# A change to a kernel

A Trainium2 kernel in Tile for eight cores. Each change is traced through the code before it is run; then its result is given, and at the end why.

## The inputs

From the reference program:

~~~python
D_MODEL = 1024
BATCH = 1
SEQ = 256
DEPTH = 1
HEAD_DIM = 64
N_HEADS_NA = 8
N_HEADS_DIL = 8
D_NA = N_HEADS_NA * HEAD_DIM
D_DIL = N_HEADS_DIL * HEAD_DIM
D_MIX = D_NA + D_DIL
GRID_W = 64
NA_ROWS_MAX = 8
NA_COLS = 16
DIL_CONFIGS = ((128, 1), (512, 4), (2048, 16))
Q_BLOCK = 128
PEER_HEADS = 8
PEER_NKEYS = 128
PEER_N = PEER_NKEYS * PEER_NKEYS
PEER_DKEY = 256
PEER_TOPK = 16
PEER_TOKEN_BLOCK = 128
EPS = 1e-6
kernel_name = "hybrid_na_dilated_peer_block"
_drawn_inputs = setup_float32
def setup_float32(seed: int = 0) -> dict:
    key = jax.random.key(0)
    ks = jax.random.split(key, 16)
    f32 = jnp.float32
    L, D = DEPTH, D_MODEL
    def nrm(k, shape, std):
        return jax.random.normal(k, shape, f32) * std
    return {
        "x": nrm(ks[0], (BATCH, SEQ, D), 1.0),
        "c": nrm(ks[1], (BATCH, D), 1.0),
        "ada_w": nrm(ks[2], (L, D, 6 * D), 0.5 * D ** -0.5),
        "ada_b": nrm(ks[3], (L, 6 * D), 0.01),
        "norm1_g": 1.0 + nrm(ks[4], (L, D), 0.02),
        "w_in": nrm(ks[5], (L, D, 3 * D_MIX), D ** -0.5),
        "na_rpb": nrm(ks[6], (L, N_HEADS_NA, 2 * NA_ROWS_MAX - 1, 2 * NA_COLS - 1), 0.1),
        "out_norm_na_g": 1.0 + nrm(ks[7], (L, D_NA), 0.02),
        "out_norm_dil_g": 1.0 + nrm(ks[8], (L, D_DIL), 0.02),
        "w_out": nrm(ks[9], (L, D_MIX, D), D_MIX ** -0.5),
        "norm2_g": 1.0 + nrm(ks[10], (L, D), 0.02),
        "peer_wq": nrm(ks[11], (L, D, PEER_HEADS * PEER_DKEY), D ** -0.5),
        "peer_subkeys": nrm(ks[12], (L, 2, PEER_NKEYS, PEER_DKEY // 2), (PEER_DKEY // 2) ** -0.5),
        "peer_u": nrm(ks[13], (L, PEER_N, D), D ** -0.5),
        "peer_v": nrm(ks[14], (L, PEER_N, D), 1.0),
        "final_g": 1.0 + nrm(ks[15], (D,), 0.02),
    }
def setup_float32(seed=0):
    import zlib
    import numpy as np
    out = dict(_drawn_inputs(seed))
    spreads = {}
    factors = {'norm1_g': 4.169,
     'na_rpb': 2.865,
     'out_norm_na_g': 69.623,
     'out_norm_dil_g': 71.765,
     'final_g': 23.04,
     'norm2_g': 17.964}
    for name, (base, spread) in spreads.items():
        noise = np.random.default_rng([zlib.crc32(name.encode()), seed]).standard_normal(out[name].shape)
        drawn = base * np.exp(spread * noise) if base else spread * noise
        out[name] = __import__('jax').numpy.asarray(drawn.astype(out[name].dtype))
    for name, factor in factors.items():
        out[name] = (out[name] * factor).astype(out[name].dtype)
    return out
def setup_inputs():
    return {k: jnp.asarray(v).astype(jnp.bfloat16) for k, v in setup_float32(0).items()}
~~~

## The kernel

This version passes the check below. Parts that the changes do not touch are left out, as marked.

~~~python
from contextlib import ExitStack
import numpy as np
import ml_dtypes
import concourse.bass as bass
import concourse.tile as tile
from concourse import mybir
F32 = mybir.dt.float32
F16 = mybir.dt.float16
BF16 = mybir.dt.bfloat16
I32 = mybir.dt.int32
U16 = mybir.dt.uint16
AF = mybir.ActivationFunctionType
OP = mybir.AluOpType
AX = mybir.AxisListType
GROUPS = [list(range(8))]
# ... lines 16 to 29 left out
def _bias_table():
# ... lines 31 to 33 left out
    mult = (dist <= 64) * 1.0 + (dist % 4 == 0) + (dist % 16 == 0)
    logm = np.where(mult > 0, np.log(np.maximum(mult, 1e-9)), NEG)
# ... lines 36 to 43 left out
    me = np.broadcast_to(np.eye(8).astype(bf).view(np.uint16)[:, None, :], (8, 128, 8))
    return np.ascontiguousarray(np.concatenate([dil, na, me], axis=2)).reshape(1024, 584)
def kernel(tc, ins, outs):
    nc = tc.nc
    tbias = nc.inline_tensor(_bias_table(), name="tab_bias")
    out = outs[0]
    pid = nc.partition_id()
    v, s, g, pe, sy = nc.vector, nc.scalar, nc.gpsimd, nc.tensor, nc.sync
    ET = mybir.EngineType
    def after(inst, dep, why="bulk load behind an exchange"):
        tc.add_manual_dep(inst.ins, dep.ins.name,
                          mybir.DependencyInfo(mybir.DependencyClass.Sync, mybir.DependencyReason.DATA), reason=why)
        return inst
    with ExitStack() as st:
        cst = st.enter_context(tc.sbuf_pool(name="cst", bufs=1))
        big = st.enter_context(tc.sbuf_pool(name="big", bufs=1))
        wk = st.enter_context(tc.sbuf_pool(name="wk", bufs=1))
        rot = st.enter_context(tc.sbuf_pool(name="rot", bufs=2))
        upl = st.enter_context(tc.sbuf_pool(name="upl", bufs=5))
        pst = st.enter_context(tc.psum_pool(name="pst", bufs=2))
        psm = st.enter_context(tc.psum_pool(name="psm", bufs=2))
        psg = st.enter_context(tc.psum_pool(name="psg", bufs=2))
        st.enter_context(tc.manual_schedule(engines={ET.PE, ET.Activation, ET.DVE, ET.SP}))
        def exchange(dst, src, ready_behind, **pat):
            with tc.collective(replica_groups=GROUPS, shared_outs=[dst], sems=1) as cc:
                for signal in cc.barrier_signals:
                    tc.add_manual_dep(signal, ready_behind.ins.name, mybir.DependencyInfo(
                        mybir.DependencyClass.Sync, mybir.DependencyReason.DATA), reason="apart from the transposes")
                (recv,) = cc.sems
                inc = cc.remote_dma_broadcast_einops(dst, src, remote_sem=recv, **pat)
                cc.wait_inc(recv, inc, acquire=[dst])
        def exchanges(items):
            with tc.collective(replica_groups=GROUPS, shared_outs=[i[0] for i in items], sems=len(items)) as cc:
                incs = [cc.remote_dma_broadcast_einops(d, x, remote_sem=sem, **pat)
# ... lines 78 to 83 stand in the diff
        sy.dma_start(out=xa[:, 0, :], in_=ins["x"][0][0:128, :])
        s.dma_start(out=ct[:], in_=ins["c"].rearrange("o p -> p o"))
        s.preload_act_table_set("natural_log_exp_and_others")
        adaw = big.tile([128, 6144], BF16, name="adaw", tag="adaw")
        adsrc = ins["ada_w"][0]
        sy.dma_start(out=adaw[:, 0:2048], in_=adsrc[:, 0:2048])
        sy.dma_start(out=xa[:, 1, :], in_=ins["x"][0][128:256, :])
        vrow = cst.tile([56, 128], BF16, name="vrow")
        sy.dma_start(out=vrow[0:48, :], in_=ins["ada_b"].rearrange("o (k p) -> (o k) p", p=128))
        sy.dma_start(out=vrow[48:56, :], in_=ins["norm1_g"].rearrange("o (k p) -> (o k) p", p=128))
        win = big.tile([128, 8, 6, 64], BF16, name="win", tag="r3")
        wsrc = ins["w_in"].rearrange("o (k p) (c n) -> p (o k) c n", p=128, n=512)
        def load_win_b(a, b, k0, k1):
            return sy.dma_start(out=win[:, k0:k1, 2 * a + b, :], in_=wsrc[:, k0:k1, 3 * b + a, bass.ds(pid * 64, 64)])
        def load_win(a):
            for b in range(2):
                load_win_b(a, b, 0, 8)
        load_win_b(0, 0, 0, 8)
        load_win_b(0, 1, 0, 6)
        dif = cst.tile([128, 128], I32, name="dif")
        g.iota(dif[:], pattern=[[1, 128]], base=0, channel_multiplier=-1)
        sumi = cst.tile([128, 128], I32, name="sumi")
        g.iota(sumi[:], pattern=[[1, 128]], base=0, channel_multiplier=1)
        par = cst.tile([16, 128], I32, name="par")
        g.iota(par[:], pattern=[[0, 128]], base=0, channel_multiplier=1)
        zero = cst.tile([128, 256], BF16, name="zero")
        v.memset(zero[:], 0.0)
        def warm(n, pool=psg, tag="g"):
            wp = pool.tile([128, 256], F32, name="wp", tag=tag)
            for _ in range(n):
                pe.matmul(wp[:], lhsT=zero[:, 0:128], rhs=zero[:], start=True, stop=True)
        warm(6)
        identb = cst.tile([128, 128], BF16, name="identb")
        v.tensor_scalar(out=identb[:], in0=dif[:], scalar1=0, scalar2=None, op0=OP.is_equal)
        ident16 = cst.tile([128, 128], F16, name="ident16")
# ... lines 119 to 123 left out
        ident64 = cst.tile([128, 128], F16, name="ident64")
        v.tensor_scalar(out=ident64[:], in0=ident16[:], scalar1=DIL_SCALE, scalar2=None, op0=OP.mult)
# ... lines 126 to 133 left out
        code = cst.tile([128, 78], I32, name="code")
# ... lines 135 to 137 left out
        iotaA = cst.tile([128, 16, 16], F16, name="iotaA")
# ... lines 139 to 154 left out
        v.tensor_scalar(out=sg[:], in0=ct[:], scalar1=-1.0, scalar2=80.0, op0=OP.mult, op1=OP.min)
        def rpow(dst, ss):
            t = rot.tile(list(ss.shape), F32, name="lnt")
            s.activation(out=t[:], in_=ss, func=AF.Ln, bias=epst[0:ss.shape[0], :])
            s.activation(out=dst, in_=t[:], func=AF.Exp, scale=-0.5)
# ... lines 160 to 163 left out
        warm(6, pst, "t")
# ... lines 165 to 167 left out
        diag = wk.tile([128, 2, 128], F16, name="diag")
        def modulate(lo, n, act=False):
            ps = psm.tile([128, n], F32, name="mps", tag="m")
            for f in range(n):
                fc = 128 * (lo + f)
                last = pe.matmul(ps[:, f:f + 1], lhsT=adaw[:, fc:fc + 128], rhs=sc16[:], start=True, stop=True)
            mine = wk.tile([128, n], F32, name="mymod%d" % lo)
            s.activation(out=mine[:], in_=ps[:], func=AF.Copy) if act else v.tensor_copy(out=mine[:], in_=ps[:])
            got = last
            parts = wk.tile([128, 8, n], F32, name="mod8_%d" % lo)
            return got, parts, (parts[:], mine[:], dict(repeat="R p f -> S p R f"))
# ... lines 179 to 182 left out
        def mod_sum(dst, parts, lo, n):
            v.tensor_reduce(out=dst, in_=parts[:].rearrange("p r f -> p f r"), axis=AX.X, op=OP.add)
            return v.tensor_tensor(out=dst, in0=dst, in1=vec[:, lo:lo + n], op=OP.add)
        junk = big.tile([128, 2, 1024], BF16, name="junk", tag="wout")
        sc16 = cst.tile([128, 1], F16, name="sc16")
        def silu():
# ... lines 189 to 191 left out
            v.tensor_tensor(out=sc16[:], in0=sg[:], in1=ct[:], op=OP.mult)
        def squares(b):
            s.activation(out=junk[:, b, 0:512], in_=xa[:, b, 0:512], func=AF.Square, accum_out=ssx[:, b, 0:1])
            v.scalar_tensor_tensor(out=junk[:, b, 512:1024], in0=xa[:, b, 512:1024], scalar=1.0, in1=xa[:, b, 512:1024],
                                   op0=OP.mult, op1=OP.mult, accum_out=ssx[:, b, 1:2])
            if b == 0:
                silu()
            v.tensor_scalar(out=ss1[:, b:b + 1], in0=ssx[:, b, 1:2], scalar1=1.0 / 1024, scalar2=EPS, op0=OP.mult, op1=OP.add)
            s.activation(out=ss1[:, b:b + 1], in_=ssx[:, b, 0:1], func=AF.Ln, bias=ss1[:, b:b + 1], scale=1.0 / 1024)
            s.activation(out=r0[:, b:b + 1], in_=ss1[:, b:b + 1], func=AF.Exp, scale=-0.5)
        def diagonal(b):
            v.tensor_scalar(out=diag[:, b, :], in0=identb[:], scalar1=r0[:, b:b + 1], scalar2=None, op0=OP.mult)
        CK = range(8)
        xTp = [(psm if j % 2 == 0 else psg).tile([128, 2, 256], F32, name="xTp%d" % j, tag="s" if j % 2 == 0 else "g")
# ... lines 206 to 212 left out
        got_my, parts1, m_exchange = modulate(0, 16)
        exchanges([m_exchange])
        squares(1)
        vec = cst.tile([128, 72], F32, name="vec")
        vps = pst.tile([128, 56], BF16, name="vps", tag="t")
# ... lines 218 to 226 left out
        v.scalar_tensor_tensor(out=A1[:], in0=modA[:, 8:16], scalar=1.0, in1=vec[:, 48:56], op0=OP.add, op1=OP.mult)
# ... lines 228 to 231 left out
        after(load_win_b(0, 1, 6, 8), got_my)
        load_win(1)
        sy.dma_start(out=rpb[:], in_=bass.AP(rh.tensor, 4 * 31 - 48, [[1, 64], [31, 7], [1, 64]]))
        bias = big.tile([128, 584], U16, name="bias", tag="bias")
        sy.dma_start(out=bias[:], in_=tbias[bass.ds(pid * 128, 128), :])
        load_win(2)
        dilb = bias[:, 0:512].bitcast(F16).rearrange("p (b k) -> p b k", b=2)
# ... lines 239 to 244 left out
        hT = big.tile([128, 8, 256], F16, name="hT", tag="r2")
        for k in CK:
            i = xTp[k // 2][:, k % 2, :]
            if (k // 2) % 2 == 0:
                hT_inst = v.tensor_scalar(out=hT[:, k, :], in0=i, scalar1=A1[:, k:k + 1], scalar2=modA[:, k:k + 1],
                                          op0=OP.mult, op1=OP.add)
            else:
                s.activation(out=hT[:, k, :], in_=i, func=AF.Identity, scale=A1[:, k:k + 1], bias=modA[:, k:k + 1])
        iotaT = cst.tile([128, 128, 16], F16, name="iotaT")
        iota_inst = g.iota(iotaT[:], pattern=[[1, 128], [0, 16]], base=0, channel_multiplier=0,
               allow_small_or_imprecise_dtypes=True)
        tc.add_manual_dep(iota_inst.ins, hT_inst.ins.name,
                          mybir.DependencyInfo(mybir.DependencyClass.NoSync, mybir.DependencyReason.DATA),
                          reason="not ahead of the exchanges")
        sps = [[(psm if h == 0 else psg).tile([128, 256], F32, name="sp%d%d" % (h, b), tag="s" if h == 0 else "g")
                for b in range(2)] for h in range(2)]
        pps = [psm.tile([128, 256], F32, name="pp%d" % j, tag="m") for j in range(2)]
        qk = [wk.tile([128, 256], F16, name="qk%d" % j) for j in range(2)]
        vv = wk.tile([128, 2, 128], F16, name="vv")
        oT = wk.tile([128, 256], F16, name="oT")
# ... lines 265 to 268 left out
        v_evac = [pst.tile([128, 128], F32, name="ppv", tag="t") for _ in range(2)]
# ... lines 270 to 278 left out
        s.activation(out=qk[0][:], in_=pps[0][:], func=AF.Copy, scale=0.125)
# ... lines 280 to 283 left out
        for b in range(2):
            for half in range(2):
                lo = 3 - 2 * b - half
                pe.matmul(sps[0][b][64 * half:64 * half + 64, :], lhsT=flip[0:64, 0:64],
# ... lines 288 to 295 left out
        for h in (1, 0):
            for b in range(2):
                mx = wk.tile([128, 1], F32, name="mx%d%d" % (h, b))
                v.tensor_reduce(out=mx[:], in_=sps[h][b][:], axis=AX.X, op=OP.max, negate=True)
                p = wk.tile([128, 256], F16, name="p%d%d" % (h, b))
# ... lines 301 to 305 left out
        def scale_p(h, b):
            p = ps_[h, b]
            v.tensor_scalar(out=p[:], in0=p[:], scalar1=sms[h, b][:], scalar2=None, op0=OP.mult)
# ... lines 309 to 318 left out
        for b in range(2):
            s.activation(out=vv[:, b, :], in_=v_evac[b][:], func=AF.Copy)
        ptp1 = psm.tile([128, 2, 2, 128], F16, name="ptp1", tag="m")
        ptp0 = [(psm, psg)[b].tile([128, 2, 128], F16, name="ptp0%d" % b, tag="mg"[b]) for b in range(2)]
        mod2 = psg.tile([128, 24], F32, name="mps", tag="g")
# ... lines 324 to 327 left out
        pTs = [wk.tile([128, 2, 2, 128], F16, name="pT%d" % h) for h in range(2)]
        s.activation(out=pTs[1][:], in_=ptp1[:], func=AF.Copy)
# ... lines 330 to 332 left out
        s.activation(out=mine_b[:], in_=mod2[:], func=AF.Copy)
        parts2 = wk.tile([128, 8, 24], F32, name="mod8_16")
        m2_exchange = (parts2[:], mine_b[:], dict(repeat="R p f -> S p R f"))
# ... lines 336 to 342 left out
        v.tensor_scalar(out=oT[:], in0=ops[:], scalar1=ogf[:], scalar2=None, op0=OP.mult)
        vx = pst.tile([128, 272], BF16, name="vx", tag="t")
# ... lines 345 to 349 left out
        s.activation(out=vec[:, 56:72], in_=vx[:, 0:16], func=AF.Copy)
        xcT = wk.tile([128, 256], BF16, name="xcT")
        s.activation(out=xcT[:], in_=vx[:, 16:272], func=AF.Copy)
        warm(2, pst, "t")
# ... lines 354 to 357 left out
        oall = big.tile([128, 8, 256], F16, name="oall", tag="r0")
        ss16 = wk.tile([16, 256], BF16, name="ss16")
        exchanges([m2_exchange] + [(oall[64 * h:64 * h + 64], oT[64 * h:64 * h + 64, :],
                                    dict(repeat="R (a b) f -> S (R a) b f", sizes=dict(a=8))) for h in range(2)] + [
                   (ss16[:], ssb[:], dict(repeat="R p f -> S (R p) f"))])
        skT = cst.tile([128, 2, 128], BF16, name="skT")
        skp = psm.tile([128, 2, 128], BF16, name="skp", tag="s")
        for j in range(2):
            pe.transpose(skp[:, j, :], subk[:, j, :], identb[:])
        v.tensor_copy(out=skT[:].rearrange("p q (m j) -> p j q m", j=2), in_=skp[:].rearrange("p j (q m) -> p j q m", q=2))
        Uq = [upl.tile([128, 4, 1024], BF16, name="uq") for _ in range(2)]
        us = ins["peer_u"].rearrange("o (a b) d -> a (o b) d", a=128)
        vs = ins["peer_v"].rearrange("o (a b) d -> a (o b) d", a=128)
        bulk = []
        def load_rows(dst, src, il, dep=None, c0=0, c1=1024):
            d = sy.dma_start(out=dst[:, il % 4, c0:c1], in_=src[:, bass.ds(pid * 16 + il, 1), c0:c1])
            if dep is not None:
                after(d, dep)
            if len(bulk) >= 3 and c1 != 256:
                after(d, bulk[-3], "paced bulk load")
            bulk.append(d)
        wq = big.tile([128, 8, 256], BF16, name="wq", tag="wq")
        for il in range(6):
            load_rows(Uq[il // 4], us, il, got_o if il == 3 else None)
        sy.dma_start(out=wq[:], in_=ins["peer_wq"].rearrange("o (k p) n -> p (o k) n", p=128))
        UT = big.tile([128, 16, 8, 128], BF16, name="UT")
        gl = big.tile([128, 16, 256], F16, name="gl")
        done_t = [0]
        Vq = []
        def load_v():
            del bulk[:]
            Vq.extend(upl.tile([128, 4, 1024], BF16, name="uq") for _ in range(4))
            for c0, n in ((0, 512), (512, 256), (768, 256)):
                for il in range(0, 16, 1024 // n):
                    d = sy.dma_start(out=Vq[il // 4][:, il % 4:il % 4 + 1024 // n, c0:c0 + n],
# ... lines 393 to 399 stand in the diff
        uts = []
        def u_transposes_pe(il, halves=(0, 1)):
            done_t[0] = il + halves[-1]
            for hf in halves:
                pool, tag = (psg, "g") if wide[0] and il % 2 else (pst, "t")
                ut = pool.tile([128, 4, 128], BF16, name="ut", tag=tag)
                for c in range(4):
                    cc_ = 4 * hf + c
                    pe.transpose(ut[:, c, :], Uq[il // 4][:, il % 4, 128 * cc_:128 * cc_ + 128], identb[:])
                uts.append((il, hf, ut))
        def u_evac(ev):
            for e in ev:
                il, hf, ut = uts.pop(0)
                if e == "v":
                    v.tensor_copy(out=UT[:, il, 4 * hf:4 * hf + 4, :], in_=ut[:])
                else:
                    s.activation(out=UT[:, il, 4 * hf:4 * hf + 4, :], in_=ut[:], func=AF.Copy)
        def u_transposes(ev, upto):
            while done_t[0] < upto:
                u_transposes_pe(done_t[0])
                u_evac(ev)
        u_transposes("ss", 1)
        modB = cst.tile([128, 24], F32, name="modB")
        mod_sum(modB[:], parts2, 16, 24)
        G1, SH2, SC2 = modB[:, 0:8], modB[:, 8:16], modB[:, 16:24]
        mine2 = wk.tile([128, 2, 8], F32, name="mine2")
        A2 = mine2[:, 1, :]
        v.scalar_tensor_tensor(out=A2, in0=SC2, scalar=1.0, in1=vec[:, 56:64], op0=OP.add, op1=OP.mult)
        v.tensor_copy(out=mine2[:, 0, :], in_=G1)
        v.tensor_tensor(out=mine2[:], in0=mine2[:], in1=myhot.unsqueeze(1).broadcast_to([128, 2, 8]), op=OP.mult)
        own2 = cst.tile([128, 2], F32, name="own2")
        v.tensor_reduce(out=own2[:], in_=mine2[:], axis=AX.X, op=OP.add)
        h2n = wk.tile([128, 8, 264], F16, name="h2n")
        v.tensor_copy(out=h2n[:, :, 256], in_=SH2)
        u_transposes("vv", 2)
        dG = wk.tile([128, 128], F16, name="dG")
        v.tensor_scalar(out=dG[:], in0=ident16[:], scalar1=own2[:, 0:1], scalar2=None, op0=OP.mult)
# ... lines 437 to 441 left out
        for k in range(8):
            for h in range(2):
                sl = slice(64 * h, 64 * h + 64)
                pe.matmul(yps[h][:], lhsT=wcol[sl, k, :], rhs=oall[sl, k, :], start=(k == 0), stop=(k == 7))
# ... lines 446 to 452 left out
        tw = [wk.tile([128, 256], F16, name="tw%d" % h) for h in range(2)]
        for h in range(2):
            v.tensor_tensor(out=tw[h][:], in0=yps[h][:], in1=r1[h][:], op=OP.mult)
        pe.matmul(x2p[:], lhsT=identb[:], rhs=xcT[:], start=True, stop=False)
        u_transposes_pe(2)
        for h in range(2):
            pe.matmul(x2p[:], lhsT=dG[:], rhs=tw[h][:], start=False, stop=(h == 1))
        u_evac("sv")
        h2o = wk.tile([128, 256], F16, name="h2o")
        sq2 = wk.tile([128, 256], BF16, name="sq2")
        s.activation(out=h2o[:], in_=x2p[:], func=AF.Copy, scale=own2[:, 1:2])
        s.activation(out=sq2[:], in_=x2p[:], func=AF.Square)
        u_transposes_pe(3)
        u_transposes_pe(4)
        ss2p = psm.tile([1, 256], F32, name="ss2p", tag="m")
        pe.matmul(ss2p[:], lhsT=ones[:, 0:1], rhs=sq2[:], start=True, stop=True)
        u_evac("vv")
        v.tensor_copy(out=x2[:], in_=x2p[:])
        ss2b = wk.tile([1, 256], BF16, name="ss2b")
        got_h = v.tensor_copy(out=ss2b[:], in_=ss2p[:])
        u_evac("ss")
        u_transposes_pe(5)
        qbp = psm.tile([128, 2], F32, name="qbp", tag="s")
        for q in range(2):
            for c in range(8):
                pe.matmul(qbp[:, q:q + 1], lhsT=wq[:, c, 128 * q:128 * q + 128], rhs=h2n[:, c, 256:257],
                          start=(c == 0), stop=(c == 7))
        u_evac("vv")
        qb = cst.tile([128, 2], F32, name="qb")
        v.tensor_copy(out=qb[:], in_=qbp[:])
        warm(3, psm, "s")
        h2T = big.tile([128, 8, 256], F16, name="h2T", tag="r1")
        ss8 = wk.tile([8, 256], BF16, name="ss8")
        xnew = wk.tile([128, 8, 32], F32, name="xnew")
        exchanges([(h2T[:], h2o[:], dict(repeat="R p f -> S p R f")),
                   (ss8[:], ss2b[:], dict(repeat="R p f -> S (R p) f")),
                   (xnew[:], x2[:], dict(rearrange="R p (S t) -> S p R t"))])
        transposed = []
# ... lines 491 to 496 stand in the diff
            ap_ = psm.tile([128, 257], F32, name="ap", tag="m")
            for c in range(8):
                pe.matmul(ap_[:], lhsT=UT[:, il, c, :], rhs=h2n[:, c, 0:257], start=(c == 0), stop=(c == 7))
            ub = rot.tile([128, 1], F32, name="ub")
            s.activation(out=ub[:], in_=ap_[:, 256:257], func=AF.Copy)
            s.activation(out=gl[:, il, :], in_=ap_[:, 0:256], func=AF.Gelu, bias=ub[:])
        load_v()
        r2 = wk.tile([128, 256], F16, name="r2")
        r2p = psm.tile([128, 256], F32, name="r2p", tag="m")
        pe.matmul(r2p[:], lhsT=one8[:], rhs=ss8[:], start=True, stop=True)
        rpow(r2[:], r2p[:])
        s.preload_act_table_set("gelu_and_others")
        qT = wk.tile([128, 2, 256], F16, name="qT")
        qf = wk.tile([128, 2, 256], F32, name="qf", tag="w2b")
# ... lines 511 to 519 stand in the diff
            o = qT[:, q, :].rearrange("p (h r t) -> p r h t", h=2, r=8)
# ... lines 521 to 527 stand in the diff
                pe.matmul(scp[:, q, b, :], lhsT=qT[:, q, 128 * b:128 * b + 128], rhs=skT[:, q, :], start=True, stop=True)
        ge = wk.tile([128, 2, 16], F32, name="ge")
        def route():
            scs = wk.tile([128, 4, 128], I32, name="scs", tag="w2c")
            v.scalar_tensor_tensor(out=scs[:], in0=scp[:].rearrange("p q b n -> p (q b) n").bitcast(I32), scalar=-128,
                                   in1=iota7[:].unsqueeze(1).broadcast_to([128, 4, 128]),
                                   op0=OP.bitwise_and, op1=OP.bitwise_or)
            top = wk.tile([128, 2, 2, 16], F32, name="top")
            topf = top[:].rearrange("p q b a -> p (q b) a")
            x0 = scs[:].bitcast(F32)
            x1 = wk.tile([128, 4, 128], F32, name="x1", tag="w2a")
            for i in range(4):
                v.max(out=topf[:, i, 0:8], in_=x0[:, i, :])
            for i in range(4):
                v.match_replace(out=x1[:, i, :], in_to_replace=topf[:, i, 0:8], in_values=x0[:, i, :], imm_value=-3.0e38)
            for i in range(4):
                v.max(out=topf[:, i, 8:16], in_=x1[:, i, :])
            tix = wk.tile([128, 4, 16], I32, name="tix")
            v.tensor_scalar(out=tix[:], in0=topf.bitcast(I32), scalar1=127, scalar2=None, op0=OP.bitwise_and)
            tixb = wk.tile([128, 4, 16, 16], F16, name="tixb", tag="w2d")
            g.tensor_copy(out=tixb[:], in_=tix[:].unsqueeze(3).broadcast_to([128, 4, 16, 16]))
            cand = wk.tile([128, 2, 78], F32, name="cand")
            for (o, a0, na, nb) in ((0, 0, 2, 16), (32, 2, 2, 5), (42, 4, 12, 3)):
                v.tensor_tensor(out=cand[:, :, o:o + na * nb].rearrange("p b (x y) -> p b x y", y=nb),
                                in0=top[:, 0, :, a0:a0 + na].unsqueeze(3).broadcast_to([128, 2, na, nb]),
                                in1=top[:, 1, :, 0:nb].unsqueeze(2).broadcast_to([128, 2, na, nb]), op=OP.add)
            ci = cand[:].bitcast(I32)
            v.scalar_tensor_tensor(out=ci, in0=ci, scalar=-256, in1=code[:].unsqueeze(1).broadcast_to([128, 2, 78]),
                                   op0=OP.bitwise_and, op1=OP.bitwise_or)
            best = wk.tile([128, 2, 16], F32, name="best")
            c1 = wk.tile([128, 2, 78], F32, name="c1")
            for b in range(2):
                v.max(out=best[:, b, 0:8], in_=cand[:, b])
            for b in range(2):
# ... lines 562 to 569 left out
            v.tensor_scalar(out=pa[:, 1], in0=bi, scalar1=15, scalar2=None, op0=OP.bitwise_and)
            paf = wk.tile([128, 4, 16], F16, name="paf")
            v.tensor_copy(out=paf[:], in_=pa[:].rearrange("p q b j -> p (q b) j"))
            gd = wk.tile([128, 2, 16], F32, name="gd")
            return paf, gd, tixb
        identf = wk.tile([128, 128], F32, name="identf")
        def route2(paf, gd, tixb):
            v.tensor_scalar(out=gd[:], in0=ge[:], scalar1=-1.0, scalar2=1.0, op0=OP.mult, op1=OP.add)
            eq = wk.tile([128, 4, 16, 16], F16, name="eq", tag="w2b")
            v.tensor_tensor(out=eq[:], in0=paf[:].unsqueeze(2).broadcast_to([128, 4, 16, 16]),
                            in1=iotaA[:].unsqueeze(1).broadcast_to([128, 4, 16, 16]), op=OP.is_equal)
            late = v.reciprocal(out=gd[:], in_=gd[:])
            v.tensor_tensor(out=eq[:], in0=eq[:], in1=tixb[:], op=OP.mult)
            v.scalar_tensor_tensor(out=ge[:], in0=ge[:], scalar=1.0, in1=gd[:], op0=OP.add, op1=OP.mult)
            v.tensor_tensor(out=eq[:, :, 0:8], in0=eq[:, :, 0:8], in1=eq[:, :, 8:16], op=OP.add)
            gz = wk.tile([128, 2], F32, name="gz")
            v.tensor_reduce(out=gz[:], in_=ge[:], axis=AX.X, op=OP.add)
            v.tensor_tensor(out=eq[:, :, 0:4], in0=eq[:, :, 0:4], in1=eq[:, :, 4:8], op=OP.add)
            v.reciprocal(out=gz[:], in_=gz[:])
            v.tensor_tensor(out=eq[:, :, 0:2], in0=eq[:, :, 0:2], in1=eq[:, :, 2:4], op=OP.add)
            pk = wk.tile([128, 2, 3, 16], F16, name="pk")
            v.tensor_copy(out=identf[:], in_=identb[:])
            v.tensor_tensor(out=pk[:, :, 2, :], in0=ge[:], in1=gz[:].unsqueeze(2).broadcast_to([128, 2, 16]), op=OP.mult)
            v.tensor_tensor(out=pk[:, :, 0:2, :].rearrange("p b q j -> p q b j"),
                            in0=eq[:, :, 0].rearrange("p (q b) j -> p q b j", b=2),
                            in1=eq[:, :, 1].rearrange("p (q b) j -> p q b j", b=2), op=OP.add)
            return pk, late
        def send_route(pk, behind):
            pkp = psg.tile([48, 256], F16, name="pkp", tag="g")
            for b in range(2):
                pe.transpose(pkp[:, 128 * b:128 * b + 128], pk[:, b].rearrange("p a b -> p (a b)"), ident16[:])
            pks = wk.tile([48, 8, 2, 16], F16, name="pks")
            got_route = v.tensor_copy(out=pks[:], in_=pkp[:].rearrange("p (b s t) -> p s b t", b=2, s=8))
# ... lines 603 to 609 stand in the diff
        el = wk.tile([128, 16, 32], F16, name="el")
        lo = wk.tile([128, 32], F16, name="lo")
        hi = wk.tile([128, 32], F16, name="hi")
        def one_hots(b, rt):
            if b == 0:
                v.tensor_scalar(out=hi[:], in0=rt[:, 1, :], scalar1=16392.5, scalar2=None, op0=OP.add)
                v.scalar_tensor_tensor(out=lo[:], in0=rt[:, 1, :], scalar=16400.0, in1=hi[:], op0=OP.add, op1=OP.subtract)
            sl = slice(16 * b, 16 * b + 16)
            v.scalar_tensor_tensor(out=eh[:, :, sl], in0=iotaT[:, 0:128:16, :], scalar=16400.0,
                                   in1=hi[:, sl].unsqueeze(1).broadcast_to([128, 8, 16]), op0=OP.add, op1=OP.is_equal)
            v.tensor_tensor(out=el[:, :, sl], in0=lo[:, sl].unsqueeze(1).broadcast_to([128, 16, 16]),
# ... lines 621 to 695 stand in the diff
                self.name, self.t0, self.n = name, t0, n
                self.xg = wk.tile([128, 2, n, 4], BF16, name="xg" + name)
                self.sq = {} if name == "a" else wk.tile([128, 8, n, 4], BF16, name="sqf" + name)
                self.cs = psg.tile([4 * n, 1], F32, name="cs" + name, tag="g")
                self.where = (pool, tag)
            def multiply(self, a, b, c0, c1, ev, then={}):
                n, w = c1 - c0, b - a
                nm = "%s_%d_%d" % (self.name, a, c0)
                ypart = wk.tile([128, 8, n, w], BF16, name="ypart" + nm)
                for c in range(c0, c1):
                    yp = psm.tile([128, 8 * w], F32, name="yp", tag="ms"[c // 2 % 2])
                    for il in range(16):
                        pe.matmul(yp[:], lhsT=Vq[il // 4][:, il % 4, 128 * c:128 * c + 128],
                                  rhs=Wv[:, il, :, a // 16, a % 16:a % 16 + w], start=(il == 0), stop=(il == 15))
                    src = yp[:].rearrange("p (s t) -> p s t", t=w)
                    if ev[c - c0] == "s":
                        s.activation(out=ypart[:, :, c - c0, :], in_=src, func=AF.Copy, scale=G2[:, c:c + 1])
                    else:
                        v.tensor_scalar(out=ypart[:, :, c - c0, :], in0=src, scalar1=G2[:, c:c + 1], scalar2=None,
                                        op0=OP.mult)
                    if c in then:
                        then[c]()
                return send(ypart[:].rearrange("p s c t -> p (s c t)"), rearrange="R p (S f) -> S p R f")
            def residual(self, a, b, c0, c1):
                self.ysum = psm.tile([128, (b - a) * (c1 - c0)], F32, name="ysum", tag="m")
                pe.matmul(self.ysum[:], lhsT=identf[:], rhs=xnew[:, c0:c1, a:b], start=True, stop=False)
            def finish(self, a, b, c0, c1, yall, on_pe, between=None):
                n, w, sl, tl = c1 - c0, b - a, slice(c0, c1), slice(a - self.t0, b - self.t0)
                if on_pe:
                    for r in range(8):
                        pe.matmul(self.ysum[:], lhsT=identb[:], rhs=yall[:, r, :], start=False, stop=(r == 7))
                    x3 = self.ysum[:].rearrange("p (c t) -> p c t", t=w)
                else:
# ... lines 729 to 733 left out
                    v.tensor_tensor(out=x3, in0=x3, in1=xnew[:, sl, a:b], op=OP.add)
# ... lines 735 to 738 left out
                else:
                    s.activation(out=self.sq[:, sl, tl, :], in_=x3.unsqueeze(3).broadcast_to([128, n, w, 4]), func=AF.Square)
                gf = vec[:, 64 + c0:64 + c1].unsqueeze(2).broadcast_to([128, n, w])
                pair = lambda ap: ap.rearrange("p (k q) t -> p k q t", q=2)
                v.tensor_tensor(out=self.xg[:, :, tl, c0 // 2:c1 // 2].rearrange("p q t k -> p k q t"), in0=pair(x3),
                                in1=gf.rearrange("p (k q) t -> p k q t", q=2), op=OP.mult)
            def sums(self, c0, c1):
                for c in range(c0, c1):
                    pe.matmul(self.cs[:], lhsT=self.sq[:, c].rearrange("p t k -> p (t k)"),
                              rhs=ones[:, 0:1], start=(c == 0), stop=(c == 7))
            def fold(self, a, c0):
                sq = self.sq[a, c0]
                w = sq.shape[2]
                self.sq[a, c0] = wk.tile([128, w], F32, name="sqs%d_%d" % (a, c0))
                v.tensor_reduce(out=self.sq[a, c0][:], in_=sq[:].rearrange("p c t -> p t c"), axis=AX.X, op=OP.add)
            def folded(self):
                n = self.n
                self.both = both = wk.tile([128, n, 4], BF16, name="sqboth")
                spread = lambda t: t[:].unsqueeze(2).broadcast_to([128, t.shape[1], 4])
                v.tensor_tensor(out=both[:, 0:16], in0=spread(self.sq[0, 0]), in1=spread(self.sq[0, 4]), op=OP.add)
                v.tensor_copy(out=both[:, 16:n], in_=spread(self.sq[16, 0]))
            def folded_sums(self):
                pe.matmul(self.cs[:], lhsT=self.both[:].rearrange("p t k -> p (t k)"), rhs=ones[:, 0:1], start=True, stop=True)
            def flips(self):
                pool, tag = self.where
                self.fp = [pool.tile([4 * self.n, 128], BF16, name="fp%s%d" % (self.name, q), tag=tag) for q in range(2)]
                for q in range(2):
                    pe.transpose(self.fp[q][:], self.xg[:, q].rearrange("p t k -> p (t k)"), identb[:])
            def norm(self):
                self.r3 = wk.tile([4 * self.n, 1], F32, name="r3_" + self.name)
                rpow(self.r3[:], self.cs[:])
            def store(self):
                fo = wk.tile([4 * self.n, 256], BF16, name="fo" + self.name)
                v.tensor_scalar(out=fo[:, 0:128], in0=self.fp[0][:], scalar1=self.r3[:], scalar2=None, op0=OP.mult)
                s.activation(out=fo[:, 128:256], in_=self.fp[1][:], func=AF.Copy, scale=self.r3[:])
                self.fall = send(fo[:], repeat="R p f -> S p R f")
            def write(self, eng):
# ... lines 776 to 784 stand in the diff
                                             5: lambda: A.finish(0, 16, 4, 8, yb, False), 6: lambda: A.fold(0, 4)})
        yd = B.multiply(CUT, 32, 0, 6, "ssssss", {3: lambda: A.finish(16, CUT, 0, 8, yc, False),
                                                 4: lambda: (A.fold(16, 0), A.folded())})
        yf = B.multiply(CUT, 32, 6, 8, "sv")
        A.folded_sums()
        A.norm()
        A.flips()
        B.residual(CUT, 32, 6, 8)
        B.finish(CUT, 32, 0, 6, yd, False, A.store)
        B.finish(CUT, 32, 6, 8, yf, True)
        B.sums(0, 6)
        B.sums(6, 8)
# ... lines 797 to 802 stand in the diff
~~~

## The check

Each version is built for the chip and then run in the instruction-level simulator with its race detector on. The run must end, and the outputs must be finite and agree with the reference within bounds. A version can fail by a data race, a semaphore race, a deadlock, NaN or inf, wrong values, a read of memory that it has not written, or a refusal by the build. The simulator fills memory that was never written with NaN and refuses most reads of bytes that still belong to an earlier tile. Tile gives a tile its slot at its first write; tiles of one tag take their slots in the order in which the code first writes them, while other ready work may be reordered; a deadlock over slots is found when the kernel is built.

## Change 1, to the kernel above

~~~diff
--- before.py
+++ after.py
@@ -78,6 +78,15 @@
                         for (d, x, pat), sem in zip(items, cc.sems)]
                 for (d, x, pat), sem, inc in zip(items, cc.sems, incs):
                     cc.wait_inc(sem, inc, acquire=[d])
+        def open_sends(lands):
+            held = ExitStack()
+            cc = held.enter_context(tc.collective(replica_groups=GROUPS, shared_outs=lands, sems=len(lands)))
+            slots = list(cc.sems)
+            def send(dst, src, **pat):
+                sem = slots.pop(0)
+                inc = cc.remote_dma_broadcast_einops(dst, src, remote_sem=sem, **pat)
+                cc.wait_inc(sem, inc, acquire=[dst])
+            return held, slots, send
         ct = cst.tile([128, 1], BF16, name="ct")
         subk = cst.tile([128, 2, 128], BF16, name="subk")
         xa = big.tile([128, 2, 1024], BF16, name="xa", tag="r1")
@@ -393,7 +402,7 @@
                                      in_=vs[:, bass.ds(pid * 16 + il, 1024 // n), c0:c0 + n])
                     if len(bulk) == 1:
                         after(d, transposed[-1])
-                    elif len(bulk) in (6, 7, 8, 9):
+                    elif len(bulk) in (5, 6, 7, 12, 13, 14, 15):
                         after(d, bulk[-3], "paced bulk load")
                     bulk.append(d)
         wide = [True]
@@ -491,6 +500,8 @@
         for il, n in ((6, 2), (8, 4), (12, 4)):
             d = sy.dma_start_transpose(out=UT[:, il:il + n].rearrange("p i c e -> p (i c) e"),
                                        in_=us[:, bass.ds(pid * 16 + il, n), :].rearrange("a i d -> a (i d)"))
+            if il == 6:
+                after(d, got_h)
             transposed.append(d)
         sy.dma_start(out=adaw[:, 5120:6144], in_=adsrc[:, 5120:6144])
         def a_block(il):
@@ -511,9 +522,10 @@
         def normalise(eng, c0, c1):
             eng.tensor_tensor(out=h2n[:, c0:c1, 0:256], in0=h2T[:, c0:c1, :],
                               in1=r2[:].unsqueeze(1).broadcast_to([128, c1 - c0, 256]), op=OP.mult)
-        normalise(g, 5, 8)
+        normalise(g, 6, 8)
+        normalise(v, 0, 3)
+        normalise(v, 3, 6)
         for q in range(2):
-            normalise(v, q, q + 1)
             pp = psm.tile([128, 256], F32, name="pq", tag="s")
             for c in range(8):
                 pe.matmul(pp[:], lhsT=wq[:, c, 128 * q:128 * q + 128], rhs=h2T[:, c, :], start=(c == 0), stop=(c == 7))
@@ -521,7 +533,7 @@
             v.tensor_tensor(out=qf[:, q, :], in0=pp[:], in1=r2[:], op=OP.mult)
             v.tensor_scalar(out=o, in0=qf[:, q, :].rearrange("p (r h t) -> p r h t", h=2, t=16), scalar1=qb[:, q:q + 1],
                             scalar2=None, op0=OP.add)
-        normalise(v, 2, 5)
+        a_block(0)
         scp = psm.tile([128, 2, 2, 128], F32, name="scp", tag="s")
         for q in range(2):
             for b in range(2):
@@ -603,7 +615,7 @@
             rt = wk.tile([128, 3, 32], F16, name="rt")
             exchange(rt[:], pks[:].rearrange("p s b t -> p (s b t)"), behind,
                      rearrange="R (k j) (S t) -> S (R j) k t", sizes=dict(k=3))
-            after(bulk[3], got_route)
+            after(bulk[2], got_route)
             return rt
         ohs = big.tile([128, 2, 2, 128, 16], F16, name="ohs", tag="wout")
         eh = wk.tile([128, 8, 32], F16, name="eh")
@@ -621,75 +633,77 @@
                             in1=iotaA[:], op=OP.is_equal)
             v.tensor_tensor(out=eh[:, :, sl], in0=eh[:, :, sl],
                             in1=rt[:, 2, sl].unsqueeze(1).broadcast_to([128, 8, 16]), op=OP.mult)
-            for t0 in (0, 8):
+            one_hots_half(b, rt, 0)
+        def one_hots_half(b, rt, half):
+            for t0 in (8 * half,):
                 sl, ts = slice(16 * b + t0, 16 * b + t0 + 8), slice(t0, t0 + 8)
                 v.tensor_tensor(out=ohs[:, b, 0, :, ts], in0=rt[:, 0, sl].unsqueeze(1).broadcast_to([128, 128, 8]),
                                 in1=iotaT[:, :, ts], op=OP.is_equal)
                 v.tensor_tensor(out=ohs[:, b, 1, :, ts].rearrange("p (h l) t -> p h l t", l=16),
                                 in0=eh[:, :, sl].unsqueeze(2).broadcast_to([128, 8, 16, 8]),
                                 in1=el[:, :, sl].unsqueeze(1).broadcast_to([128, 8, 16, 8]), op=OP.mult)
-        gss = [big.tile([128, 128, 16], F16, name="gs%d" % b, tag="r%d" % b) for b in range(2)]
-        def gate_matrix(b, tqs, ev):
-            gs = gss[b]
-            for tq in tqs:
-                pool, tag = ((psg, "g"), (pst, "t"))[tq // 2]
+        gss = [big.tile([128, 2, 128, 8], F16, name="gs%d" % b, tag="r%d" % b) for b in range(2)]
+        grs = [big.tile([128, 2, 8, 16, 8], F16, name="gr%d" % b, tag="r%d" % (2 + b)) for b in range(2)]
+        def gate_matrix(b, half, send_gates):
+            gs, gr = gss[b][:, half], grs[b][:, half]
+            for q in range(2):
+                pool, tag = ((psg, "g"), (pst, "t"))[half]
                 gp = pool.tile([128, 4, 128], F32, name="gp", tag=tag)
                 for tl in range(4):
-                    t = 4 * tq + tl
+                    t = 8 * half + 4 * q + tl
                     pe.matmul(gp[:, tl, :], lhsT=ohs[:, b, 0, :, t], rhs=ohs[:, b, 1, :, t], start=True, stop=True)
-                o, i = gs[:, :, 4 * tq:4 * tq + 4], gp[:].rearrange("p t x -> p x t")
-                last = v.tensor_copy(out=o, in_=i) if ev[tq] == "v" else s.activation(out=o, in_=i, func=AF.Copy)
-            if 3 not in tqs:
-                return None
-            after(bulk[10 + 3 * b], last)
-            gr = big.tile([128, 8, 16, 16], F16, name="gr%d" % b, tag="r%d" % (2 + b))
-            exchanges([m3_exchange][b:] + [(gr[:].rearrange("p r i t -> p r (i t)"), gs[:].rearrange("p x t -> p (x t)"),
-                                            dict(rearrange="R p (S f) -> S p R f"))])
-            return gr
+                last = s.activation(out=gs[:, :, 4 * q:4 * q + 4], in_=gp[:].rearrange("p t x -> p x t"), func=AF.Copy)
+            if b == 0 and half:
+                after(bulk[8], last)
+            send_gates(gr.rearrange("p r i t -> p r (i t)"), gs.rearrange("p x t -> p (x t)"),
+                       rearrange="R p (S f) -> S p R f")
         W = big.tile([128, 16, 256], F16, name="W")
         Wv = W[:].rearrange("p i (r h t) -> p i r h t", h=2, t=16)
         glv = gl[:].rearrange("p i (r h t) -> p i r h t", h=2, t=16)
-        def weigh(iq, b, gr):
-            sl = slice(4 * iq, 4 * iq + 4)
-            v.tensor_tensor(out=Wv[:, sl, :, b, :], in0=gr[:, :, sl, :].rearrange("p r i t -> p i r t"),
-                            in1=glv[:, sl, :, b, :], op=OP.mult)
+        def weigh(b, half):
+            for iq in range(4):
+                sl, ts = slice(4 * iq, 4 * iq + 4), slice(8 * half, 8 * half + 8)
+                v.tensor_tensor(out=Wv[:, sl, :, b, ts], in0=grs[b][:, half, :, sl, :].rearrange("p r i t -> p i r t"),
+                                in1=glv[:, sl, :, b, ts], op=OP.mult)
         parts_r = route()
-        for il in range(3):
+        for il in range(1, 4):
             a_block(il)
-        a_block(3)
+        for il in range(4, 7):
+            a_block(il)
         s.activation(out=ge[:], in_=ge[:], func=AF.Tanh, scale=0.5)
         pk, behind = route2(*parts_r)
-        for il in range(4, 9):
+        for il in range(7, 10):
             a_block(il)
         rts = send_route(pk, behind)
+        _, parts3, m3_exchange = modulate(40, 8, True)
+        gate_lands = [parts3[:]] + [grs[b][:, h] for b in range(2) for h in range(2)]
+        gate_sends, gate_slots, send_gates = open_sends(gate_lands)
+        send_gates(*m3_exchange[:2], **m3_exchange[2])
         one_hots(0, rts)
+        one_hots_half(0, rts, 1)
+        for il in range(10, 14):
+            a_block(il)
+        gate_matrix(0, 0, send_gates)
+        a_block(14)
+        gate_matrix(0, 1, send_gates)
         one_hots(1, rts)
-        for il in range(9, 13):
-            a_block(il)
-        _, parts3, m3_exchange = modulate(40, 8, True)
-        gr0 = gate_matrix(0, (0, 1, 2, 3), "ssss")
-        a_block(13)
-        a_block(14)
         G2 = cst.tile([128, 8], F32, name="G2")
         mod_sum(G2[:], parts3, 40, 8)
-        gate_matrix(1, (0, 1), "ssss")
         a_block(15)
-        for iq in range(4):
-            weigh(iq, 0, gr0)
-        gr1 = gate_matrix(1, (2, 3), "ssss")
+        weigh(0, 0)
+        weigh(0, 1)
+        gate_matrix(1, 0, send_gates)
+        one_hots_half(1, rts, 1)
         s.preload_act_table_set("natural_log_exp_and_others")
         CUT = 24
         lands = [wk.tile([128, 8, n], BF16, name="yall%d" % n_) for n_, n in enumerate((64, 64, 8 * (CUT - 16), 6 * (32 - CUT), 2 * (32 - CUT)))]
         lands += [big.tile([n, 8, 256], BF16, name="fall%d" % n, tag=tag) for n, tag in ((4 * CUT, "adaw"), (128 - 4 * CUT, "wout"))]
-        last_sends = ExitStack()
-        cc = last_sends.enter_context(tc.collective(replica_groups=GROUPS, shared_outs=[t[:] for t in lands],
-                                                    sems=len(lands)))
-        slots = list(zip(lands, cc.sems))
         def send(src, **pat):
-            dst, sem = slots.pop(0)
-            inc = cc.remote_dma_broadcast_einops(dst[:], src, remote_sem=sem, **pat)
-            cc.wait_inc(sem, inc, acquire=[dst[:]])
+            dst = lands[sent[0]]
+            sent[0] += 1
+            last_send[0](dst[:], src, **pat)
             return dst
+        sent, last_send = [0], []
         class Part:
             def __init__(self, name, t0, t1, pool, tag):
                 n = t1 - t0
@@ -776,9 +790,16 @@
                 rows = out[0].rearrange("(r t) (k f) -> (t k) r f", t=32, k=4)
                 eng.dma_start(out=rows[4 * self.t0:4 * (self.t0 + self.n)], in_=self.fall[:])
         A = Part("a", 0, CUT, pst, "t")
-        ya = A.multiply(0, 16, 0, 4, "vsvs")
-        for iq in range(4):
-            weigh(iq, 1, gr1)
+        def rest_of_gates():
+            gate_matrix(1, 1, send_gates)
+            gate_sends.close()
+            held, _, go = open_sends([t[:] for t in lands])
+            last_send.append(go)
+            weigh(1, 0)
+            weigh(1, 1)
+            return held
+        opened = []
+        ya = A.multiply(0, 16, 0, 4, "vsvs", {1: lambda: opened.append(rest_of_gates())})
         yb = A.multiply(0, 16, 4, 8, "vsvs")
         B = Part("b", CUT, 32, psm, "s")
         yc = A.multiply(16, CUT, 0, 8, "svsvsvsv", {2: lambda: A.finish(0, 16, 0, 4, ya, False), 3: lambda: A.fold(0, 0),
@@ -797,6 +818,6 @@
         B.norm()
         B.flips()
         B.store()
-        last_sends.close()
+        opened[0].close()
         A.write(sy)
         B.write(sy)
~~~

### Trace

1. Hunks in order.
 - `open_sends(lands)` opens a collective and hands back its ExitStack, its semaphore list and a `send`.
 - `load_v` pacing moves from indices 6-9 to 5, 6, 7, 12-15.
 - The first x-bar transpose (`il == 6`) gains `after(d, got_h)`.
 - `normalise` is split g 6..8, v 0..3, v 3..6, and `a_block(0)` goes ahead of `scp`.
 - `after(bulk[3], got_route)` becomes `bulk[2]`.
 - `one_hots` keeps half 0, and `one_hots_half` does one half of 8 tokens.
 - `gss` and `grs` become half-major, on tags r0/r1 and r2/r3. `gate_matrix(b, half, send_gates)` sends each half, and `bulk[8]` waits for `last` of (0,1).
 - `weigh(b, half)` and the main sequence are reordered, with one collective of 5 semaphores for the gates.
 - The last collective (7 lands) opens in `rest_of_gates`, inside the first `multiply`, and closes through `opened[0]`.

2. Does `h2n` get every chunk before `a_block(0)`? The ranges are 6..8 on GpSimd and 0..3 and 3..6 on VectorE: chunks 0-7, columns 0-255, each once. Column 256 comes from `v.tensor_copy(out=h2n[:, :, 256], in_=SH2)`. `UT[:, 0]` was filled by `u_transposes("ss", 1)`. PSUM: `ap` takes psm "m" after `r2p`; `pq`, `pq`, `scp` keep to "s", so no tag order inverts. Gelu follows `s.preload_act_table_set("gelu_and_others")`. Nothing is missing here.

3. Is each `a_block` run once? Trips are 0; 1-3; 4-6; 7-9; 10-13; 14; 15. That is sixteen. `weigh(0, 0)` reads `glv[:, sl, :, 0, ...]` for all il and comes after `a_block(15)`.

4. Can the transpose dependency close a ring? `got_h` is the DVE copy of `ss2p`; its producers are `sq2`, `x2p`, the yps products, and evacuations of UT 0-4 from `Uq`, whose loads precede the transposes on SP. `a_block(6)` now stands before Tanh, so `late` waits for transpose 0. Transpose 0 needs only `got_h`, the loads and what the h exchange gives, none behind `late`. The chain is forward.

5. SP pacing. `load_v` emits 8 + 4 + 4 = 16 DMAs, indices 0-15.
 - Index 1 waits for `transposed[-1]`.
 - 5 waits for 2, 6 for 3, 7 for 4; 12 for 9, up to 15 for 12.
 - `bulk[2]` waits for `got_route`, a DVE copy of `pkp`. It rests on `route2`, Tanh and a_blocks 0-9, so on transposes 6..8 and 8..12, which are ahead of the loads on SP.
 - `bulk[8]` waits for the ACT copy of gate (0,1). Ahead of it on ACT are a_blocks up to 14 (third transpose) and `modulate(40, 8, True)`. The latter needs `adaw[:, 5120:6144]`, whose load stands before `load_v()`.
 Does any of that read `Vq`? `Vq` is first read in `multiply`, after every one of them. Slots: upl has 5, and `Uq` 2 plus `Vq` 4 makes 6, so the last `Vq` takes the first `Uq` slot. PE transposes 0-3 released it long before. No ring.

6. One-hots. `hi` and `lo` are computed for all 32 tokens at b = 0. Half 0 for b = 0 writes `ohs[:, 0, ..., 0:8]`, and `one_hots_half(0, rts, 1)` writes 8:16 before `gate_matrix(0, 0)`. `one_hots(1, rts)` fills b = 1 tokens 0-7 before `gate_matrix(1, 0)`. `one_hots_half(1, rts, 1)` comes before `gate_matrix(1, 1)`. Each gate matmul reads t = 8·half + 4q + tl: (1,1), q = 1, tl = 3 gives 15, written.

7. Gate layout. `gs` is [128, 128, 8]; q = 0 fills t 0-3 and q = 1 fills 4-7. Flattened that is 1024 = S 8 × f 128, where f = 16 i × 8 t. The destination is [128, 8, 128] from (r, i, t) = (8, 16, 8). Expert x = 16·S + i matches `pid * 16 + il`. In `weigh`, [p, 4, 8, 8] meets [p, 4, 8, 8] on all three operands, with `ts` = 8·half..8·half+8. Token order is right, and bytes per tile stay 2·128·8·2 = 4096, as before.

8. Does a send read bytes that are being rewritten? Send (0,0) reads `gss[0][:, 0]` while ACT writes `gss[0][:, 1]`: bytes 0-2047 against 2048-4095. No reuse follows.
 Slots: r0 was `oall`, last read by the yps matmuls. r1 was `h2T`, last read by `normalise` and the q matmuls. r2 and r3 held `hT` and `win`. All these readers are earlier in the code.

9. Semaphores of the gate collective. There are five lands and five pops: m3, (0,0), (0,1), (1,0), (1,1). Each has its own semaphore and its own `wait_inc`, so no two sends can satisfy one wait. `gate_sends.close()` follows the fifth. The last collective has seven lands: ya, yb, yc, yd, yf and two `store` sends. `lands[sent[0]]` and `slots.pop(0)` advance together, so index and semaphore agree.

10. Is the shape of a shared landing a problem? `shared_outs` gets `grs[b][:, h]` as 4-D, while the acquire gets the merged `gr.rearrange(...)`. The bytes are the same contiguous 2048. Whether the builder compares shapes rather than bytes is not printed; this stays a residual risk.

11. `rest_of_gates` runs at c = 1 of the first multiply, before that call's `return send(...)`, so `last_send[0]` exists. Does DVE block there? `weigh(1, 0)` and `weigh(1, 1)` wait for sends fed by PE, ACT and Pool. The ACT copies of (1,1) stand behind only the c = 1 evacuation; PE has already issued those gate matmuls ahead of c = 2. DVE's c = 2 evacuation comes later and nothing before needs it.
 PSUM: `gate_matrix(1, 1)` uses pst "t"; `flips` uses it later; `A.cs` in psg is first written in `folded_sums`. No slot inversion.

12. The `fall` landing on tag "wout" follows `ohs`. The collective opens after `gate_matrix(1, 1)` is traced, so the last `ohs` reads precede the acquire. The "adaw" landing follows `modulate(40, 8, True)`. Both releases are on PE work that does not need the new collective.

13. `W`: the first two multiplies read h index 0, written by `weigh(0, 0)` and `weigh(0, 1)`. `multiply(16, CUT, ...)` reads index 1, written at c = 1 of the first. `G2` is built by `mod_sum` after the m3 wait and before `A.multiply`. The b = 1 writes and b = 0 reads are disjoint elements.

14. Crossbar transposes beside remote writes: the Trainium skill's page "Debugging Trainium Hangs" warns of a hard hang. The gate signals carry no explicit dependency, but they trail the route exchange in the trace. The gate data follows a_blocks up to 14, which consume the last transpose. The m3 send follows `got_route`, itself behind a_block(9) only on PE, so the third transpose could still run. Tile is described as serialising transposes against remote-DMA sends, which covers that send.

15. Weighing: no ring, missing writer or mismatched shape was found. The riskiest new access is the peers' write into `grs[b][:, half]` under one early barrier. It is closed by `cc.wait_inc(sem, inc, acquire=[dst])` with one semaphore per half, before the `weigh` of that half. Remaining doubts are the builder's view of sliced landings and the unseen signal ordering. The forecast is a pass.

Verdict before the run: it passes the check (chance of passing: 77 in 100).

### Result

The version passed the check.

## Why change 1 passed

A near version read memory that it had not written, or went out of bounds:

~~~text
concourse.bass_interp.WorkerFailure: Worker process crashed during simulation: 1 (exit code 1), 3 (exit code 1), 4 (exit code 1), 5 (exit code 1), 6 (exit code 1), 7 (exit code 1), 8 (exit code 1)
Worker 1 raised RuntimeError: Attempt to read data for sbuf tensor gl_504 (id: 79) accessed memory that's partially uninitialized
(The other workers' errors are in this exception's `raised`, and on stderr.)
~~~

From that version to this one:

~~~diff
--- before.py
+++ after.py
@@ -690,7 +690,7 @@
         G2 = cst.tile([128, 8], F32, name="G2")
         mod_sum(G2[:], parts3, 40, 8)
+        a_block(15)
         weigh(0, 0)
         weigh(0, 1)
-        a_block(15)
         gate_matrix(1, 0, send_gates)
         one_hots_half(1, rts, 1)
~~~

The easiest place to break was the order of the gate work against the last block of `gl`. `weigh(0, 0)` runs `iq` = 0 to 3, and at `iq` = 3 its slice 12 to 16 reads `glv[:, sl, :, b, ts]` for blocks 12, 13, 14 and 15. Block 15 is written only by `a_block(15)`, through the Gelu activation into `gl[:, il, :]`. Here `a_block(15)` stands before `weigh(0, 0)` and `weigh(0, 1)`, so the build sees a write to order the DVE read behind.

In the near version the call stood after both. The read was then traced with no earlier writer of block 15, and seven workers crashed. The one error printed, that of worker 1, is "sbuf tensor gl_504 ... accessed memory that's partially uninitialized". "Partially" fits one missing block of sixteen: 0 to 14 were already written. The message does not name the reading instruction, but `weigh(0, 0)` at `iq` = 3 is likely, being the first `gl` read that includes block 15. The deciding rule comes from the code's order and the check's statement on unwritten memory: a dependency that Tile itself draws from a read can only point to a write that comes earlier in the code.

The trace in hindsight. The forecast was right. Step 3 decided it: `weigh(0, 0)` comes after `a_block(15)`. Step 4 is false in "evacuations of UT 0-4": block 4 is transposed on PE before `got_h`, but its `u_evac("ss")` comes after `got_h`, so only blocks 0 to 3 are evacuated by then; the chain is forward all the same. Step 14 is false in "The gate data follows a_blocks up to 14": the first gate send, `gate_matrix(0, 0, send_gates)`, follows `a_block(13)` only. Block 13 already reads the third transpose, so the conclusion stands. Its "The m3 send follows `got_route`" does not rest on a data tie, since `parts3` and its source have none to it. Step 15 is false in "closed by `cc.wait_inc(sem, inc, acquire=[dst])`" for the peers' write: that call orders this core's later accesses, while `shared_outs` and the barrier signals guard the landing. The pass settles step 10's builder doubt at the build, and step 15's signal doubt for the simulator only. A hang on the chip from transposes beside remote writes is not run.

To carry over. When producer blocks are interleaved anew with a consumer that reads slices of several blocks, take the consumer's last slice and check that every block in it has its writer earlier in the code.
